# A change to a kernel

A Trainium2 kernel in raw Bass. Each change is traced through the code before it is run; then its result is given, and at the end why.

## The inputs

From the reference program:

~~~python
D_MODEL = 1024
BATCH = 1
SEQ = 512
DEPTH = 1
CHUNK = 64
PLE_DIM = 256
SB_HEADS = 8
SB_HEAD_DIM = 64
SB_WIDTH = SB_HEADS * SB_HEAD_DIM
SGU_GROUPS = 8
SGU_WIDTH = 512
SGU_GROUP_DIM = SGU_WIDTH // SGU_GROUPS
SGU_BLOCK = 128
QBLK = 128
N_EXPERTS = 32
TOP_K = 4
D_EXPERT = 1024
SWIGLU_ALPHA = 1.702
SWIGLU_LIMIT = 7.0
MOE_BLOCK = 128
EPS = 1e-6
SPLITS = (SB_WIDTH, SB_WIDTH, SB_WIDTH, SGU_WIDTH, SGU_WIDTH, D_MODEL, D_MODEL)
IN_COLS = sum(SPLITS)
kernel_name = 'hybrid_stickbreak_sgu_moe_block'
_drawn_inputs = setup_inputs
def setup_inputs(seed: int = 0) -> dict:
    key = jax.random.key(seed)
    ks = jax.random.split(key, 24)
    f32 = jnp.float32
    nrm = lambda k, shape, s: jax.random.normal(k, shape, f32) * s
    gain = lambda k, shape: 1.0 + 0.02 * jax.random.normal(k, shape, f32)
    return {
        'x': jax.random.normal(ks[0], (BATCH, SEQ, D_MODEL), f32),
        'p': jax.random.normal(ks[1], (DEPTH, BATCH, SEQ, PLE_DIM), f32),
        'g_mix': gain(ks[2], (DEPTH, D_MODEL)),
        'w_in': nrm(ks[3], (DEPTH, D_MODEL, IN_COLS), D_MODEL ** -0.5),
        'w_out_a': nrm(ks[4], (DEPTH, SB_WIDTH, D_MODEL), SB_WIDTH ** -0.5),
        'w_out_b': nrm(ks[5], (DEPTH, SGU_WIDTH, D_MODEL), SGU_WIDTH ** -0.5),
        'w_out': nrm(ks[6], (DEPTH, D_MODEL, D_MODEL), D_MODEL ** -0.5),
        'sgu_norm': gain(ks[7], (DEPTH, SGU_WIDTH)),
        'sgu_w': nrm(ks[8], (DEPTH, SGU_GROUPS, SGU_BLOCK, SGU_BLOCK), SGU_BLOCK ** -0.5),
        'sgu_b': 1.0 + 0.02 * jax.random.normal(ks[9], (DEPTH, SGU_GROUPS, SGU_BLOCK), f32),
        'g_moe': gain(ks[10], (DEPTH, D_MODEL)),
        'w_router': nrm(ks[11], (DEPTH, D_MODEL, N_EXPERTS), D_MODEL ** -0.5),
        'b_router': nrm(ks[12], (DEPTH, N_EXPERTS), 0.01),
        'w1': nrm(ks[13], (DEPTH, N_EXPERTS, D_MODEL, 2 * D_EXPERT), D_MODEL ** -0.5),
        'b1': nrm(ks[14], (DEPTH, N_EXPERTS, 2 * D_EXPERT), 0.02),
        'w2': nrm(ks[15], (DEPTH, N_EXPERTS, D_EXPERT, D_MODEL), D_EXPERT ** -0.5),
        'b2': nrm(ks[16], (DEPTH, N_EXPERTS, D_MODEL), 0.02),
        'g_ple': gain(ks[17], (DEPTH, D_MODEL)),
        'w_ple_gate': nrm(ks[18], (DEPTH, D_MODEL, D_MODEL), D_MODEL ** -0.5),
        'w_ple_proj': nrm(ks[19], (DEPTH, PLE_DIM, D_MODEL), PLE_DIM ** -0.5),
        'g_final': gain(ks[20], (D_MODEL,)),
    }
def setup_inputs(seed=0):
    import zlib
    import numpy as np
    out = dict(_drawn_inputs(seed))
    spreads = {}
    factors = {'b1': 6.145, 'b2': 7.048, 'g_ple': 45.33, 'g_final': 8.691}
    for name, (base, spread) in spreads.items():
        noise = np.random.default_rng([zlib.crc32(name.encode()), seed]).standard_normal(out[name].shape)
        drawn = base * np.exp(spread * noise) if base else spread * noise
        out[name] = jnp.asarray(drawn.astype(out[name].dtype))
    for name, factor in factors.items():
        out[name] = (out[name] * factor).astype(out[name].dtype)
    return out
~~~

## The kernel

This version passes the check below. Parts that the changes do not touch are left out, as marked.

~~~python
from contextlib import ExitStack
import concourse.bass as bass
from concourse import mybir
ALU = mybir.AluOpType
ACT = mybir.ActivationFunctionType
F32 = mybir.dt.float32
BF16 = mybir.dt.bfloat16
I32 = mybir.dt.int32
U32 = mybir.dt.uint32
AX_X = mybir.AxisListType.X
P = 128
EPS = 1e-6
SWIGLU_ALPHA = 1.702
SWIGLU_LIMIT = 7.0
TOP_K = 4
SLOTS = 64
SGU_CHUNK = 64
def hybrid_block(nc, x, p, g_mix, w_in, w_out_a, w_out_b, w_out, sgu_norm, sgu_w, sgu_b, g_moe, w_router,
                 b_router, w1, b1, w2, b2, g_ple, w_ple_gate, w_ple_proj, g_final, out, dbg=None):
    T, D = x.shape[1], x.shape[2]
    NT = T // P
    KD = D // P
    WIDTH = w_out_a.shape[1]
    KW = WIDTH // P
    HD = 64
    HP = WIDTH // (2 * HD)
    GROUPS = sgu_w.shape[1]
    E = w_router.shape[2]
    DE = w2.shape[2]
    PLE = p.shape[3]
    KP = PLE // P
    MAX_BLOCKS = (E * (SLOTS - 1) + T * TOP_K) // SLOTS
    NG = MAX_BLOCKS + 1
    ROWS = T + SLOTS
    CH = KD * WIDTH
    assert CH == 4096 and D == 1024 and DE == 1024 and NT == 4 and E == 32
    with ExitStack() as ctx:
        def sb(name, shape, dt=F32):
            return ctx.enter_context(nc.sbuf_tensor(name, shape, dt))
        def sem(name):
            return ctx.enter_context(nc.semaphore(name))
        c_rows = nc.dram_tensor("c_rows", (T, D), F32).ap()
        acc_rows = nc.dram_tensor("acc_rows", (ROWS, D), F32).ap()
        pp_rows = nc.dram_tensor("pp_rows", (T, D), F32).ap()
        acc_halves = acc_rows.rearrange("r (h n) -> (r h) n", h=2)
        arena = sb("arena", [P, 11 * CH])
        def chunk(i, lo=0, n=CH):
            return arena[:, i * CH + lo:i * CH + lo + n]
# ... lines 49 to 66 left out
        ident = sb("ident", [P, P])
        tri = sb("tri", [P, P])
        neg1 = sb("neg1", [P, P])
# ... lines 70 to 72 left out
        xT = sb("xT", [P, KD, SLOTS])
        act_work = sb("act_work", [P, 3 * 512])
        glu, sig, lin = (act_work[:, 512 * i:512 * i + 512].rearrange("p (b n) -> p b n", b=2) for i in range(3))
        out_work = sb("out_work", [P, 2 * 512])
# ... lines 77 to 83 left out
        sgu_g_c = sb("sgu_g_c", [P, KW])
        sgu_b_bc = out_work[:, 0:512].rearrange("p (g t) -> p g t", g=GROUPS // 2)
        b_router_bc = sb("b_router_bc", [P, E])
        w_router_sb = sb("w_router_sb", [P, KD, E])
        small = sb("small", [P, 64])
        bn6 = sb("bn6", [P, NT, 6])
        bn2 = sb("bn2", [P, NT, 2])
        iota_i = sb("iota_i", [P, NG], I32)
        iota_f = sb("iota_f", [P, NG])
        tok1_f = sb("tok1_f", [P, NT])
        pad_c = sb("pad_c", [P, 2])
        pad_i = sb("pad_i", [P, 6], I32)
        tok_idx = sb("tok_idx", [P, NG], I32)
        dst_idx = sb("dst_idx", [P, NG], I32)
        gate_tab = sb("gate_tab", [P, NG])
        cum_i = sb("cum_i", [P, E + 1], I32)
        side_i = sb("side_i", [P, E + 1], I32)
        perm_i = sb("perm_i", [P, E + 1], I32)
        g_idx = sb("g_idx", [SLOTS, 1], I32)
        s_idx = sb("s_idx", [P, 1], I32)
        g_moe_bc = xg
        place_oh = out_work[:, :].rearrange("p (pos e) -> p pos e", e=E)
        place_v = act_work[:, 0:E * E].rearrange("p (pos e) -> p pos e", e=E)
        ATT = (NT + 3 + 2 + 1) * P
        att_e = [chunk(9, 0, ATT), chunk(9, ATT, ATT)]
        att_s = [chunk(9, 2 * ATT, ATT), act_work[:, 0:ATT]]
        cT = out_work[:, :].rearrange("p (k t) -> p k t", k=KD)
        route = chunk(9).rearrange("p (j n) -> p j n", j=NT * TOP_K)
        lg = sb("lg", [P, NT, E])
        top_v = sb("top_v", [P, NT, 8])
        top_i = sb("top_i", [P, NT, 8], U32)
        top_f = sb("top_f", [P, NT, 8])
        onehot = xT[:, :, :].rearrange("p k s -> p (k s)").rearrange("p (t k e) -> p t k e", t=NT, k=TOP_K)
        mask = sb("mask", [P, NT, E])
        mask_b = sb("mask_b", [P, NT, E], BF16)
        gates = sb("gates", [P, NT, TOP_K])
        gsum = sb("gsum", [P, NT])
        grec = sb("grec", [P, NT])
        nmax = sb("nmax", [P, NT])
        n_blk = sb("n_blk", [P, 2, E])
        cum_f = sb("cum_f", [P, E + 1])
        heavy = sb("heavy", [P, 6, E])
        n_heavy = sb("n_heavy", [P, 8])
        base64 = sb("base64", [P, E])
        zeros_e = sb("zeros_e", [P, E])
        posm = sb("posm", [P, NT, E])
        pos = sb("pos", [P, NT * TOP_K])
        pos_i = sb("pos_i", [P, 3, NT * TOP_K], I32)
        pos_f = lg[:, 0, 0:2 * NT * TOP_K].rearrange("p (a j) -> p a j", a=2)
        load_i = pos_i[:, :, :].rearrange("p a j -> p (a j)")[:, 0:E]
        tab_t = xT[:, 0:2, :]
        ps = ctx.enter_context(nc.psum_tensor("ps", [P, 8, 512], F32))
        s = {n: sem(n) for n in (
            "small_in", "g_bc_in", "wm_in", "bias_in", "x_again", "const_dve", "const_pool", "ident_ok",
            "sq_done", "rms_ok", "sqrt_done", "xn_ok", "xT_tr", "aT_act", "aT_dve", "wm_tr", "wmT_ok",
            "unit_done", "evac_act", "evac_dve", "z_done", "tri_done",
            "abs_ok", "ln_ok", "exp_ok", "sp_ok", "sp_masked", "w_ok", "w_masked",
            "ln_stats", "ln_std", "vs_ok", "ob_ok", "ob_tmp", "merged_ok", "oa_ok",
            "h_ok", "h_sq", "h_var", "h_std", "c_ok", "c_tr", "cT_ok", "logit_done", "c_written", "acc_done",
            "top_ok", "gexp_ok", "mask_ok", "rank_done", "route_ok", "table_done", "tables_ok",
            "dve_step", "act_step", "pool_step", "bias_ok",
            "tx_done", "xg_in", "xT_ok", "hA_done", "hB_done", "glu_ok", "sig_ok", "act_ok",
            "tA_done", "actT_ok", "mm2lo_done", "y_done", "y_ok", "y_free", "sel_ok", "moe_step", "tx_turn", "dma_turn", "load_turn",
            "p_in", "p_tr", "pT_ok", "pp_done", "pp_ok", "pp_written", "pp_in", "t_sq", "t_var", "t_std", "t_rec",
            "h_tr", "hT_act", "hT_dve",
            "pg_done", "pg_sig", "h2_ok", "f_sq", "f_var", "f_std", "out_ok", "out_written",
        )}
        w1_in = [sem(f"w1_in_{j}") for j in range(4)]
        w2lo_in = [sem(f"w2lo_in_{j}") for j in range(2)]
# ... lines 153 to 155 left out
        GROUP_BUF = {"q": 2, "k": 3, "v": 6, "vs": 7, "u": 2, "ga0": 3, "ga1": 6, "gb0": 7, "gb1": 2,
                     "woa": 3, "wob": 2, "wo0": 7, "wo1": 6}
        LOAD_ORDER = ["q", "k", "v", "vs", "u", "ga0", "ga1", "gb0", "gb1", "woa", "wo1", "wo0", "wob"]
        COLS = {"q": 0, "k": 1, "v": 2, "u": 3, "vs": 4, "ga0": 5, "ga1": 6, "gb0": 7, "gb1": 8}
# ... lines 160 to 162 left out
        PER = len(fill) // HP // 2
# ... lines 164 to 175 left out
        MIX_UNITS = len(units)
        units += [("wo", j) for j in range(2 * NT)]
        ON_ACT = ("q", "v", "vs", "u", "ga0", "ga1", "gb0", "gb1", "out")
# ... lines 179 to 184 left out
        def unit_bank(u):
            return ps[:, 6 + (unit_no[u] - 1) % 2, :]
# ... lines 187 to 196 left out
        def tr_bank(t):
            return 6 * (t % 2)
        def logit_ps(t):
            return ps[:, 3 if t == NT - 1 else 2, t * E:(t + 1) * E]
        def ring_wait(eng, g):
            eng.wait_ge(ring_in[GROUP_BUF[g]], ring_count[g])
        OFF = {0: 0, 1: 512, 3: 896, 2: 1024}
        w_in_v = w_in[0].rearrange("(k p) n -> p k n", p=P)
        def ring_view(g, k=KD):
            return chunk(GROUP_BUF[g]).rearrange("p (k n) -> p k n", k=k)
# ... lines 207 to 210 left out
        wproj = chunk(10, 0, 2048).rearrange("p (k n) -> p k n", k=KP)
        p_sb = chunk(10, 2048, 1024).rearrange("p (t c) -> p t c", t=NT)
        pT = chunk(10, 3072, 1024).rearrange("p (k t) -> p k t", k=KP)
# ... lines 214 to 225 left out
        def _(sp):
# ... lines 227 to 232 left out
            for j in range(GROUPS):
                sp.dma_start(sgu_b_bc[64 * (j % 2):64 * (j % 2) + 64, j // 2, :],
                             sgu_b[0, j:j + 1, :].to_broadcast([64, P])).then_inc(s["small_in"], 16)
            sp.dma_start(b_router_bc[:], b_router[0:1, :].to_broadcast([P, E])).then_inc(s["small_in"], 16)
            sp.dma_start(w_router_sb[:], w_router[0].rearrange("(k p) e -> p k e", p=P)).then_inc(s["small_in"], 16)
            sp.dma_start(wm_raw, sgu_w[0].rearrange("g t s -> t g s")).then_inc(s["wm_in"], 16)
# ... lines 239 to 251 left out
            for g in LOAD_ORDER[:4]:
                load_group(g)
            sp.dma_start(g_moe_bc[:], g_moe[0:1, :].to_broadcast([P, D])).then_inc(s["g_bc_in"], 16)
            for i in range(3):
                sp.dma_start(bias_f32[32 * i:32 * i + 32, 0:2 * DE], b1[0]).then_inc(s["bias_in"], 16)
# ... lines 257 to 263 left out
            sp.wait_ge(s["ob_ok"], GROUPS // 2)
            sp.dma_start(wproj, w_ple_proj[0].rearrange("(k p) n -> p k n", p=P)).then_inc(s["p_in"], 16)
            sp.dma_start(p_sb, p[0, 0].rearrange("(t p) d -> p t d", p=P)).then_inc(s["p_in"], 16)
            def arrival(j, n):
                if j < 8:
                    return w1_in[j % 4], 16 * (2 * n + j // 4 + 1)
                return (w2lo_in if j < 10 else w2hi_in)[j % 2], 16 * (n + 1)
            def load_piece(j, e, side):
                k = slice(2 * (j % 4), 2 * (j % 4) + 2)
                if j < 8:
                    dst = w1_buf[:, side, j // 4, k, :]
                    src = w1_v[:, e, k, DE * (j // 4):DE * (j // 4 + 1)]
                else:
                    h2 = slice(2 * (j % 2), 2 * (j % 2) + 2)
                    dst = w2lo_buf[:, side, h2, :] if j < 10 else w2hi_buf[:, h2, :]
                    src = w2_v[:, e, 2 * (j - 8):2 * (j - 8) + 2, :]
                sp.dma_start(dst, src).then_inc(arrival(j, 0)[0], 16)
            def load_first(js, e):
                for i, j in enumerate(js):
                    if i >= 3:
                        sp.wait_ge(*arrival(js[i - 3], e))
                    load_piece(j, e, e)
# ... lines 286 to 291 left out
            load_first(range(6), 1)
            sp.wait_ge(s["pp_ok"], NT)
            sp.dma_start(pp_rows.rearrange("(t p) n -> p t n", p=P), pp_out).then_inc(s["pp_written"], 16)
            sp.wait_ge(s["pp_written"], 16)
            sp.wait_ge(s["tables_ok"], 1)
            sp.wait_ge(s["xg_in"], 16)
            load_first(range(6, 10), 1)
# ... lines 299 to 301 left out
            with sp.Fori(2, E) as pos_:
# ... lines 303 to 306 left out
                AT = 4
# ... lines 308 to 329 left out
            wg_v = w_ple_gate[0].rearrange("(k p) n -> p k n", p=P)
            sp.wait_ge(s["hA_done"], nb)
            sp.dma_start(wg[:, :, 0:512], wg_v[:, :, 0:512]).then_inc(wg_in[0], 16)
            sp.wait_ge(s["acc_done"], 16 * (NT + 1) + nb * 16)
            for t in range(NT):
                sp.dma_start(hf[:, t, :], acc_rows[t * P:(t + 1) * P, :]).then_inc(acc_in[t], 16)
                if t == 1:
                    sp.dma_start(wg[:, :, 512:], wg_v[:, :, 512:]).then_inc(wg_in[1], 16)
            sp.dma_start(gf_bc, g_final.rearrange("(a d) -> a d", a=1).to_broadcast([P, D])).then_inc(s["pp_in"], 16)
            sp.dma_start(pp, pp_rows.rearrange("(t p) n -> p t n", p=P)).then_inc(s["pp_in"], 16)
            for t in range(NT):
# ... lines 341 to 346 left out
        def _(pe):
            def wait_unit_bank(u):
                n = unit_no[u]
                if n > 2:
                    e, c = evac_of[units[n - 3]]
                    pe.wait_ge(s[e], c)
# ... lines 353 to 364 left out
            def product_T(u, w, j, rhs, nk):
                for k in range(nk):
                    last = pe.matmul(unit_bank(u), w[:, k, j * P:(j + 1) * P], rhs[:, k, :],
                                     start=(k == 0), stop=(k == nk - 1))
                return last
# ... lines 370 to 454 left out
            def c_transposes(t):
                pe.wait_ge(s["c_ok"], t + 1)
                for k in range(KD):
                    last = pe.transpose(ps[:, k // 4, (k % 4) * P:(k % 4 + 1) * P], xs[:, t, k * P:(k + 1) * P],
                                        ident[:, :])
                last.then_inc(s["c_tr"], 1)
            def logits(t):
                pe.wait_ge(s["cT_ok"], t + 1)
                for k in range(KD):
                    last = pe.matmul(logit_ps(t), cT[:, k, :], w_router_sb[:, k, :],
                                     start=(k == 0), stop=(k == KD - 1))
                last.then_inc(s["logit_done"], 1)
# ... lines 467 to 481 left out
            pe.wait_ge(s["h_ok"], 2 * NT)
            for k in range(KP):
                for t in range(NT):
                    last = pe.transpose(ps[:, 6 + k, t * P:(t + 1) * P], p_sb[:, t, k * P:(k + 1) * P], ident[:, :])
            last.then_inc(s["p_tr"], 1)
            logits(3)
            pe.wait_ge(s["mask_ok"], 2)
            for t in range(NT):
                for t2 in range(t + 1):
                    pe.matmul(ps[:, 2, t * E:(t + 1) * E], (upper_b if t2 == t else ones_b)[:, :], mask_b[:, t2, :],
                              start=(t2 == 0), stop=(t2 == t))
            for t in range(NT):
                last = pe.matmul(ps[:, 2, NT * E:(NT + 1) * E], ones_b[:, :], mask_b[:, t, :],
                                 start=(t == 0), stop=(t == NT - 1))
            last.then_inc(s["rank_done"], 1)
            pe.wait_ge(s["pT_ok"], 1)
            for t in range(NT):
                if t > 1:
                    pe.wait_ge(s["pp_ok"], t - 1)
                for n in range(2):
                    for k in range(KP):
                        last = pe.matmul(ps[:, 4 + 2 * (t % 2) + n, :], pT[:, k, t * P:(t + 1) * P],
                                         wproj[:, k, n * 512:(n + 1) * 512], start=(k == 0), stop=(k == KP - 1))
                last.then_inc(s["pp_done"], 1)
            for j in range(NT * TOP_K):
                if j % TOP_K == 0:
                    pe.wait_ge(s["route_ok"], j // TOP_K + 1)
                last = pe.matmul(ps[:, 0, 0:2 * NG], route[:, j, 0:P], route[:, j, P:P + 2 * NG],
                                 start=(j == 0), stop=(j == NT * TOP_K - 1))
            last.then_inc(s["table_done"], 1)
            def x_transposes():
                for k in range(KD):
                    last = pe.transpose(ps[:, 3, k * SLOTS:(k + 1) * SLOTS], xg[0:SLOTS, k * P:(k + 1) * P],
                                        ident[0:SLOTS, 0:SLOTS])
                last.then_inc(s["tx_done"], 1)
            def act_transposes(g, b):
                pe.wait_ge(s["act_ok"], 2 * g + b + 1)
                for c in range(2):
                    last = pe.transpose(ps[:, 4 + b, c * P:(c + 1) * P], glu[:, b, c * P:(c + 1) * P], ident[:, :])
                last.then_inc(s["tA_done"], 1)
            pe.wait_ge(s["xg_in"], 16)
            x_transposes()
            def experts_block(g, e, n_load, side):
                pe.wait_ge(s["sel_ok"], e + 1)
                pe.wait_ge(s["xT_ok"], g + 1)
                for b in range(2):
# ... lines 528 to 531 left out
                    for k in range(KD):
# ... lines 533 to 536 left out
                        for half in range(2):
                            last = pe.matmul(ps[64 * half:64 * half + 64, b, :], xT[:, k, :],
                                             w1_buf[:, side, b, k, 512 * half:512 * half + 512],
                                             start=False, stop=(k == KD - 1), skip_group_check=True)
                    last.then_inc(s["hA_done" if b == 0 else "hB_done"], 1)
                pe.wait_ge(s["xg_in"], 16 * g + 32)
                pe.sem_inc(s["tx_turn"], 1)
# ... lines 544 to 549 left out
                for b in range(2):
                    pe.wait_ge(s["actT_ok"], 2 * g + b + 1)
                    w2 = (w2lo_buf[:, side], w2hi_buf)[b]
                    for k in range(4):
# ... lines 554 to 560 left out
                        for half in range(2):
                            last = pe.matmul(ps[64 * half:64 * half + 64, 2, :],
                                             actT[:, b, k % 2, 64 * (k // 2):64 * (k // 2) + 64],
                                             w2[:, k, 512 * half:512 * half + 512],
                                             start=False, stop=(b == 1 and k == 3), skip_group_check=True)
                    last.then_inc(s["mm2lo_done" if b == 0 else "y_done"], 1)
            with pe.Fori(0, E) as e:
                first = pe.value_load(cum_i[0:1, bass.ds(e, 1)], min_val=0, max_val=MAX_BLOCKS)
# ... lines 569 to 577 left out
            def h_transposes(t):
                pe.wait_ge(acc_in[t], 16)
                if t > 1:
                    pe.wait_ge(s["hT_act"], t - 1)
                    pe.wait_ge(s["hT_dve"], t - 1)
                for k in range(KD):
                    last = pe.transpose(ps[:, tr_bank(t) + k // 4, (k % 4) * P:(k % 4 + 1) * P],
                                        hf[:, t, k * P:(k + 1) * P], ident[:, :])
                last.then_inc(s["h_tr"], 1)
            def gate(t):
                pe.wait_ge(s["hT_act"], t + 1)
                pe.wait_ge(s["hT_dve"], t + 1)
                for n in range(2):
                    if t == 0:
                        pe.wait_ge(wg_in[n], 16)
                    if t:
                        pe.wait_ge(s["pg_sig"], 2 * (t - 1) + n + 1)
                    for k in range(KD):
                        last = pe.matmul(ps[:, 2 + n, :], hT[t][:, k, :], wg[:, k, n * 512:(n + 1) * 512],
                                         start=(k == 0), stop=(k == KD - 1))
                    last.then_inc(s["pg_done"], 1)
# ... lines 599 to 604 left out
        def _(act):
# ... lines 606 to 657 left out
            def square_h(t):
                act.wait_ge(s["h_ok"], 2 * (t + 1))
                act.activation(ps[:, 4:6, :].rearrange("p b n -> p (b n)"), h[:, t, :], ACT.Square,
                               accum_out=small[:, 20 + t:21 + t]).then_inc(s["h_sq"], 1)
                act.wait_ge(s["h_var"], t + 1)
                act.activation(small[:, 28 + t:29 + t], small[:, 24 + t:25 + t], ACT.Sqrt).then_inc(s["h_std"], 1)
            def cT_copy(t):
                act.wait_ge(s["c_tr"], t + 1)
                act.activation(cT[:, :, :].rearrange("p k t -> p (k t)"), ps[:, 0:2, :].rearrange("p b n -> p (b n)"),
                               ACT.Copy).then_inc(s["cT_ok"], 1)
# ... lines 668 to 678 left out
            for t in range(NT):
                if t in (0, NT - 1):
                    act.wait_ge(s["top_ok"], 1 + t // (NT - 1))
                last = act.activation(gates[:, t, :], top_v[:, t, 0:TOP_K], ACT.Exp, bias=nmax[:, t:t + 1],
                                      accum_out=gsum[:, t:t + 1])
            last.then_inc(s["gexp_ok"], 1)
            for t in range(NT):
                act.wait_ge(s["pp_done"], t + 1)
                act.activation(pp_out[:, t, :], ps[:, 4 + 2 * (t % 2):6 + 2 * (t % 2), :].rearrange("p b n -> p (b n)"),
                               ACT.Copy).then_inc(s["pp_ok"], 1)
            def x_copy():
                act.activation(xT[:, :, :].rearrange("p k s -> p (k s)"), ps[:, 3, :], ACT.Copy).then_inc(s["xT_ok"], 1)
            act.wait_ge(s["tx_done"], 1)
            x_copy()
# ... lines 693 to 703 left out
            def hT_copy(t):
                act.wait_ge(s["h_tr"], t + 1)
                for k in range(KD // 2):
                    last = act.activation(hT[t][:, k, :], ps[:, tr_bank(t), k * P:(k + 1) * P], ACT.Copy,
                                          scale=g_ple_c[:, k:k + 1])
                last.then_inc(s["hT_act"], 1)
# ... lines 710 to 736 left out
        def _(dve):
            done = [0]
            def link(ins):
                done[0] += 1
                ins.then_inc(s["dve_step"], 1)
                dve.wait_ge(s["dve_step"], done[0])
            link(dve.memset(zeros_e[:], 0.0))
            for t in range(NT):
# ... lines 745 to 749 left out
                dve.tensor_scalar(xs[:, t, :], xs[:, t, :], small[:, 16 + t:17 + t], None,
                                  ALU.mult).then_inc(s["xn_ok"], 1)
            dve.wait_ge(s["small_in"], 16 * (5 + GROUPS))
            dve.wait_ge(s["xT_tr"], 1)
            for k in range(1, KD, 2):
                dve.tensor_scalar(aT[:, k, :], ps[:, k, :], g_mix_c[:, k:k + 1], None, ALU.mult).then_inc(s["aT_dve"], 1)
            dve.wait_ge(s["wm_tr"], 1)
            link(dve.tensor_copy(wmT[:, :, :].rearrange("p g t -> p (g t)"),
# ... lines 758 to 782 left out
            def sigmoid(u):
                g, j = u
                e, c = evac_of[u]
                dve.wait_ge(s[e], c)
                gt = (gateA if g[1] == "a" else gateB)[:, 4 * int(g[2]) + j, :]
                link(dve.tensor_scalar(gt, gt, 1.0, None, ALU.add))
                link(dve.reciprocal(gt, gt))
            for kind, a in pe_plan:
# ... lines 791 to 794 left out
                elif kind == "unit" and a == ("vs", 3):
                    dve.wait_ge(s["evac_act"], evac_of[a][1])
                    for t in range(NT):
                        link(dve.bn_stats(bn6[:, t, :], vs[:, t, :]))
                        link(dve.bn_aggr(bn2[:, t, :], bn6[:, t, :]))
                    dve.tensor_scalar(small[:, 8:12], bn2[:, :, 1], EPS, None, ALU.add).then_inc(s["ln_stats"], 1)
                elif kind == "ln":
                    dve.wait_ge(s["ln_std"], 1)
                    link(dve.reciprocal(small[:, 56:60], small[:, 12:16]))
                    for t in range(NT):
                        dve.tensor_scalar(vs[:, t, :], vs[:, t, :], bn2[:, t, 0:1], small[:, 56 + t:57 + t],
                                          ALU.subtract, ALU.mult).then_inc(s["vs_ok"], 1)
                elif kind == "z":
                    zs = [ps[:, 3 * i:3 * i + 3, :].rearrange("p b n -> p (b n)")[:, 0:ATT] for i in range(2)]
                    for i in range(2):
                        dve.wait_ge(s["ln_ok"], 2 * a + i + 1)
                        dve.scalar_tensor_tensor(out=att_s[i], in0=zs[i], scalar=0.0, in1=att_e[i],
                                                 op0=ALU.max, op1=ALU.add).then_inc(s["sp_ok"], 1)
            dve.wait_ge(s["x_again"], 16 * NT)
            dve.wait_ge(s["g_bc_in"], 16)
            for t in range(NT):
# ... lines 816 to 827 left out
                dve.scalar_tensor_tensor(out=xs[:, t, :], in0=h[:, t, :], scalar=small[:, 60 + t % 2:61 + t % 2],
                                         in1=g_moe_bc[:, :], op0=ALU.mult, op1=ALU.mult).then_inc(s["c_ok"], 1)
            dve.wait_ge(s["const_pool"], 1)
            link(dve.tensor_copy(iota_f[:, :], iota_i[:, :]))
            for ts in (range(NT - 1), range(NT - 1, NT)):
# ... lines 833 to 839 left out
                link(last)
                dve.tensor_scalar(nmax[:, sl], top_v[:, sl, 0], -1.0, None, ALU.mult).then_inc(s["top_ok"], 1)
                for t in ts:
                    last = dve.max_index(top_i[:, t, :], top_v[:, t, :], lg[:, t, :])
                link(last)
                link(dve.tensor_copy(top_f[:, sl, :], top_i[:, sl, :]))
                for t in ts:
                    last = dve.tensor_tensor(onehot[:, t, :, :],
                                             top_f[:, t, 0:TOP_K].unsqueeze(2).to_broadcast([P, TOP_K, E]),
                                             iota_f[:, 0:E].unsqueeze(1).to_broadcast([P, TOP_K, E]), ALU.is_equal)
                link(last)
                for t in ts:
                    last = dve.tensor_reduce(mask[:, t, :], onehot[:, t, :, :].rearrange("p k e -> p e k"), AX_X,
                                             ALU.add)
                link(last)
                dve.tensor_copy(mask_b[:, sl, :], mask[:, sl, :]).then_inc(s["mask_ok"], 1)
            dve.wait_ge(s["gexp_ok"], 1)
            link(dve.reciprocal(grec[:, :], gsum[:, :]))
            link(dve.tensor_tensor(gates[:, :, :], gates[:, :, :], grec[:, :].unsqueeze(2).to_broadcast([P, NT, TOP_K]),
                                   ALU.mult))
            dve.wait_ge(s["rank_done"], 1)
            cnt = ps[:, 2, NT * E:(NT + 1) * E]
            link(dve.tensor_scalar(n_blk[:, 1, :], cnt, float(SLOTS), 1.0, ALU.is_gt, ALU.add))
            for j in range(2, T // SLOTS):
                link(dve.scalar_tensor_tensor(out=n_blk[:, j % 2, :], in0=cnt, scalar=float(SLOTS * j),
                                              in1=n_blk[:, (j - 1) % 2, :], op0=ALU.is_gt, op1=ALU.add))
            nb = n_blk[:, (T // SLOTS - 1) % 2, :]
            N2 = E - 2
            hv, cnt_h, hi_n, lo_n, t0, t1 = (heavy[:, i, 2:E] for i in range(6))
            n_h, n_l, n_m, x_h, x_h1 = (n_heavy[:, i:i + 1] for i in range(5))
            link(dve.tensor_scalar(hv, nb[:, 2:E], 1.0, None, ALU.is_gt))
            link(dve.tensor_tensor_scan(cnt_h, zeros_e[:, 2:E], hv, 0.0, ALU.add, ALU.add))
            dve.tensor_copy(n_h, heavy[:, 1, E - 1:E])
            link(dve.tensor_scalar(n_l, heavy[:, 1, E - 1:E], -1.0, float(N2), ALU.mult, ALU.add))
            link(dve.tensor_tensor(n_m, n_h, n_l, ALU.min))
            link(dve.tensor_tensor(x_h, n_h, n_m, ALU.subtract))
            dve.tensor_scalar(x_h1, x_h, -1.0, None, ALU.add)
            dve.tensor_tensor(hi_n, cnt_h, hv, ALU.subtract)
            dve.tensor_tensor(heavy[:, 4, 0:1], nb[:, 1:2], nb[:, 0:1], ALU.is_lt)
            link(dve.tensor_tensor(heavy[:, 4, 1:2], nb[:, 1:2], nb[:, 0:1], ALU.is_ge))
            link(dve.tensor_tensor(lo_n, iota_f[:, 0:N2], hi_n, ALU.subtract))
            dve.tensor_scalar(t0, hi_n, x_h1, 0.0, ALU.subtract, ALU.max)
            link(dve.tensor_scalar(t1, lo_n, n_m, None, ALU.min))
            dve.tensor_tensor(t0, t0, hi_n, ALU.add)
            link(dve.scalar_tensor_tensor(out=t1, in0=t1, scalar=x_h, in1=lo_n, op0=ALU.add, op1=ALU.add))
            link(dve.tensor_tensor(t0, t0, t1, ALU.subtract))
            link(dve.tensor_tensor(t0, t0, hv, ALU.mult))
            place = heavy[:, 4, :]
            link(dve.scalar_tensor_tensor(out=t0, in0=t0, scalar=2.0, in1=t1, op0=ALU.add, op1=ALU.add))
            link(dve.tensor_tensor(place_oh, place.unsqueeze(1).to_broadcast([P, E, E]),
                                   iota_f[:, 0:E].unsqueeze(2).to_broadcast([P, E, E]), ALU.is_equal))
            link(dve.tensor_tensor(place_v, place_oh, nb.unsqueeze(1).to_broadcast([P, E, E]), ALU.mult))
            link(dve.tensor_reduce(heavy[:, 2, :], place_v, AX_X, ALU.add))
            link(dve.memset(cum_f[:, 0:1], 0.0))
            link(dve.tensor_tensor_scan(cum_f[:, 1:E + 1], zeros_e[:, :], heavy[:, 2, :], 0.0, ALU.add, ALU.add))
            link(dve.tensor_copy(cum_i[:, :], cum_f[:, :]))
            link(dve.scalar_tensor_tensor(out=place_v, in0=place_oh, scalar=float(SLOTS),
                                          in1=cum_f[:, 0:E].unsqueeze(2).to_broadcast([P, E, E]),
                                          op0=ALU.mult, op1=ALU.mult))
            link(dve.tensor_reduce(base64[:, :], place_v.rearrange("p pos e -> p e pos"), AX_X, ALU.add))
            link(dve.tensor_tensor(posm[:, :, :], ps[:, 2, 0:NT * E].rearrange("p (t e) -> p t e", t=NT),
                                   base64[:, :].unsqueeze(1).to_broadcast([P, NT, E]), ALU.add))
            dve.wait_ge(s["c_written"], 16 * NT)
            for t in range(NT):
                last = dve.tensor_tensor(onehot[:, t, :, :], onehot[:, t, :, :],
                                         posm[:, t, :].unsqueeze(1).to_broadcast([P, TOP_K, E]), ALU.mult)
            link(last)
            link(dve.tensor_reduce(pos[:, :], onehot[:, :, :, :].rearrange("p t k e -> p (t k) e"), AX_X, ALU.add))
            link(dve.tensor_copy(pos_i[:, 0, :], pos[:, :]))
            link(dve.tensor_scalar(pos_i[:, 1, :], pos_i[:, 0, :], 6, None, ALU.arith_shift_right))
            link(dve.tensor_scalar(pos_i[:, 2, :], pos_i[:, 0, :], SLOTS - 1, None, ALU.bitwise_and))
            link(dve.tensor_copy(pos_f[:, :, :], pos_i[:, 1:3, :]))
            for t in range(NT):
                ks = slice(TOP_K * t, TOP_K * t + TOP_K)
                shape = [P, TOP_K, NG]
                io = iota_f[:, :].unsqueeze(1).to_broadcast(shape)
                hot = route[:, ks, P:P + NG]
                for d in range(2):
                    dve.tensor_tensor(route[:, ks, SLOTS * d:SLOTS * d + SLOTS], io,
                                      pos_f[:, 1, ks].unsqueeze(2).to_broadcast(shape), ALU.is_equal)
                link(dve.tensor_tensor(hot, io, pos_f[:, 0, ks].unsqueeze(2).to_broadcast(shape), ALU.is_equal))
                link(dve.tensor_tensor(route[:, ks, P + NG:P + 2 * NG], hot,
                                       gates[:, t, :].unsqueeze(2).to_broadcast(shape), ALU.mult))
                dve.tensor_scalar(hot, hot, tok1_f[:, t:t + 1], None, ALU.mult).then_inc(s["route_ok"], 1)
            link(dve.tensor_tensor(place_v, place_oh, iota_f[:, 0:E].unsqueeze(1).to_broadcast([P, E, E]), ALU.mult))
            link(dve.tensor_reduce(heavy[:, 3, :], place_v, AX_X, ALU.add))
            link(dve.tensor_scalar(cum_f[:, :], iota_f[:, 0:E + 1], heavy[:, 3, 0:1], None, ALU.add))
            link(dve.tensor_copy(side_i[:, :], cum_f[:, :]))
            link(dve.tensor_scalar(side_i[:, :], side_i[:, :], 1, None, ALU.bitwise_and))
            dve.tensor_copy(load_i[:, 2:E], iota_i[:, 2:E])
            dve.tensor_copy(load_i[:, 0:2], heavy[:, 3, 0:2])
            link(dve.memset(perm_i[:, E:E + 1], 0))
            link(dve.tensor_copy(perm_i[:, 0:E], heavy[:, 3, :]))
            dve.wait_ge(s["table_done"], 1)
            tab = ps[:, 0, 0:NG]
            dve.tensor_scalar(tok_idx[:, :], tab, -1.0, 0.0, ALU.add, ALU.max)
            dve.tensor_copy(gate_tab[:, :], ps[:, 0, NG:2 * NG])
            dve.tensor_scalar(tab_t[:, 0, :], tab, 0.0, pad_c[:, 0:1], ALU.is_equal, ALU.mult)
            link(dve.tensor_scalar(tab_t[:, 1, :], tab, 2.0, pad_c[:, 1:2], ALU.mult, ALU.add))
            link(dve.tensor_tensor(dst_idx[:, :], tab_t[:, 0, :], tab_t[:, 1, :], ALU.add))
            dve.sem_inc(s["tables_ok"], 1)
            dve.sem_inc(s["y_ok"], 1)
            STEPS = 10
            def experts_block(g):
                for b in range(2):
                    hh = ps[:, b, :].rearrange("p (n two) -> p n two", two=2)
                    dve.wait_ge(s["hA_done" if b == 0 else "hB_done"], g + 1)
                    dve.tensor_scalar(glu[:, b, :], hh[:, :, 0], SWIGLU_LIMIT, None, ALU.min).then_inc(s["glu_ok"], 1)
                    dve.tensor_scalar(lin[:, b, :], hh[:, :, 1], SWIGLU_LIMIT, -SWIGLU_LIMIT, ALU.min,
                                      ALU.max).then_inc(s["moe_step"], 1)
                    dve.wait_ge(s["sig_ok"], 2 * g + b + 1)
                    dve.tensor_tensor(glu[:, b, :], glu[:, b, :], sig[:, b, :], ALU.mult).then_inc(s["moe_step"], 1)
                    dve.wait_ge(s["moe_step"], 4 * g + 2 * b + 2)
                    dve.scalar_tensor_tensor(out=glu[:, b, :], in0=lin[:, b, :], scalar=1.0, in1=glu[:, b, :],
                                             op0=ALU.add, op1=ALU.mult).then_inc(s["act_ok"], 1)
                dve.wait_ge(s["y_done"], g + 1)
                dve.wait_ge(s["acc_done"], 16 * g + 16 * (NT + 1))
                dve.tensor_scalar(y_sb[:, :], ps[:, 2, :], gate_tab[:, bass.ds(g, 1)], None,
                                  ALU.mult).then_inc(s["y_ok"], 1)
            def selector(e):
                side = dve.value_load(side_i[0:1, bass.ds(e, 1)], min_val=0, max_val=1)
                expert = dve.value_load(perm_i[0:1, bass.ds(e, 1)], min_val=0, max_val=E - 1)
                dve.tensor_copy(sel_cur[:, bass.ds(side, 1), :].rearrange("p o s -> p (o s)"),
                                sel_sb[:, bass.ds(expert, 1)].to_broadcast([96, SLOTS])).then_inc(s["sel_ok"], 1)
            selector(0)
            with dve.Fori(0, E) as e:
# ... lines 966 to 970 left out
            def hT_copy(t):
                dve.wait_ge(s["h_tr"], t + 1)
                for k in range(KD // 2, KD):
                    last = dve.tensor_scalar(hT[t][:, k, :], ps[:, tr_bank(t) + 1, (k % 4) * P:(k % 4 + 1) * P],
                                             g_ple_c[:, k:k + 1], None, ALU.mult)
                last.then_inc(s["hT_dve"], 1)
# ... lines 977 to 983 left out
            for t in range(NT):
# ... lines 985 to 999 left out
                for n in range(2):
                    sl = slice(512 * n, 512 * n + 512)
                    dve.scalar_tensor_tensor(out=outs_sb[:, t, sl], in0=hf[:, t, sl], scalar=small[:, 63:64],
                                             in1=gf_bc[:, sl], op0=ALU.mult, op1=ALU.mult).then_inc(s["out_ok"], 1)
        @block.gpsimd
        def _(pool):
            done = [0]
            def link(ins):
                done[0] += 1
                ins.then_inc(s["pool_step"], 1)
                pool.wait_ge(s["pool_step"], done[0])
# ... lines 1011 to 1042 left out
            pool.sem_inc(s["bias_ok"], 1)
            pool.dma_start(acc_rows[T:ROWS, :], x[0, 0:SLOTS, :]).then_inc(s["acc_done"], 16)
            def mask_diagonals(a):
                for t in range(NT):
                    d = a[:, OFF[t]:OFF[t] + P]
                    last = pool.affine_select(out=d, in_=d, pattern=[[1, P]], compare_op=ALU.is_gt, fill=0.0,
                                              base=0, channel_multiplier=-1)
                return last
            for hp in range(HP):
                for i in range(2):
# ... lines 1053 to 1057 left out
            for t in range(NT):
                pool.wait_ge(s["h_ok"], 2 * (t + 1))
                pool.dma_start(acc_rows[t * P:(t + 1) * P, :], h[:, t, :]).then_inc(s["acc_done"], 16)
                pool.wait_ge(s["c_ok"], t + 1)
                pool.dma_start(c_rows[t * P:(t + 1) * P, :], xs[:, t, :]).then_inc(s["c_written"], 16)
            def gather():
                pool.indirect_dma_start(out=xg[0:SLOTS, :], out_offset=None, in_=c_rows,
                                        in_offset=bass.IndirectOffsetOnAxis(ap=g_idx[:, 0:1], axis=0),
                                        ).then_inc(s["xg_in"], 16)
            pool.wait_ge(s["tables_ok"], 1)
            link(pool.tensor_copy(g_idx[:, :], tok_idx[0:SLOTS, 0:1]))
            pool.wait_ge(s["c_written"], 16 * NT)
            gather()
            base = done[0]
            def gather_next(g, n):
                pool.wait_ge(s["tx_done"], g + 1)
                pool.tensor_copy(g_idx[:, :], tok_idx[0:SLOTS, bass.ds(g + 1, 1)]).then_inc(s["pool_step"], 1)
                pool.wait_ge(s["pool_step"], base + n)
                pool.sem_inc(s["dma_turn"], 1)
                gather()
            def scatter(g, n):
                pool.wait_ge(s["acc_done"], 16 * g + 16 * (NT + 1))
                pool.tensor_copy(s_idx[:, :], dst_idx[:, bass.ds(g, 1)]).then_inc(s["pool_step"], 1)
                pool.wait_ge(s["pool_step"], base + n)
                pool.wait_ge(s["y_ok"], g + 2)
                pool.sem_inc(s["dma_turn"], 1)
                pool.indirect_dma_start(out=acc_halves, out_offset=bass.IndirectOffsetOnAxis(ap=s_idx[:, 0:1], axis=0),
                                        in_=y_sb[:, :], in_offset=None, compute_op=ALU.add).then_inc(s["acc_done"], 16)
            gather_next(0, 1)
            n_all = pool.value_load(cum_i[0:1, E:E + 1], min_val=E, max_val=MAX_BLOCKS)
            with pool.Fori(1, n_all) as g:
                gather_next(g, 2 * g)
                scatter(g - 1, 2 * g + 1)
            scatter(n_all - 1, 2 * n_all)
_INS = ["x", "p", "g_mix", "w_in", "w_out_a", "w_out_b", "w_out", "sgu_norm", "sgu_w", "sgu_b", "g_moe", "w_router",
        "b_router", "w1", "b1", "w2", "b2", "g_ple", "w_ple_gate", "w_ple_proj", "g_final"]
def kernel(**inputs):
# ... lines 1095 to 1100 left out
    for name in _INS:
        a = _np.ascontiguousarray(inputs[name])
        arrays[f"in_{name}_dram"] = a
        args.append(nc.dram_tensor(f"in_{name}_dram", a.shape, _mybir.dt.from_np(a.dtype), kind="ExternalInput").ap())
    shape = inputs["x"].shape
    args.append(nc.dram_tensor("out_0_dram", shape, _mybir.dt.float32, kind="ExternalOutput").ap())
# ... lines 1107 to 1110 left out
~~~

## The check

Each version is built for the chip and then run in the instruction-level simulator with its race detector on. The run must end, and the outputs must be finite and agree with the reference within bounds. A version can fail by a data race, a semaphore race, a deadlock, NaN or inf, wrong values, a read of memory that it has not written, or a refusal by the build. The simulator fills memory that was never written with NaN and refuses most reads of bytes that still belong to an earlier tile.

## Change 1, to the kernel above

~~~diff
--- before.py
+++ after.py
@@ -102,8 +102,8 @@
         g_idx = sb("g_idx", [SLOTS, 1], I32)
         s_idx = sb("s_idx", [P, 1], I32)
         g_moe_bc = xg
-        place_oh = out_work[:, :].rearrange("p (pos e) -> p pos e", e=E)
-        place_v = act_work[:, 0:E * E].rearrange("p (pos e) -> p pos e", e=E)
+        place_terms = out_work[:, 0:3 * E + 1]
+        place_col = out_work[:, 128:130]
         ATT = (NT + 3 + 2 + 1) * P
         att_e = [chunk(9, 0, ATT), chunk(9, ATT, ATT)]
         att_s = [chunk(9, 2 * ATT, ATT), act_work[:, 0:ATT]]
@@ -124,7 +124,6 @@
         cum_f = sb("cum_f", [P, E + 1])
         heavy = sb("heavy", [P, 6, E])
         n_heavy = sb("n_heavy", [P, 8])
-        base64 = sb("base64", [P, E])
         zeros_e = sb("zeros_e", [P, E])
         posm = sb("posm", [P, NT, E])
         pos = sb("pos", [P, NT * TOP_K])
@@ -133,6 +132,7 @@
         load_i = pos_i[:, :, :].rearrange("p a j -> p (a j)")[:, 0:E]
         tab_t = xT[:, 0:2, :]
         ps = ctx.enter_context(nc.psum_tensor("ps", [P, 8, 512], F32))
+        place_sums = ps[:, 1, 0:3 * E + 1]
         s = {n: sem(n) for n in (
             "small_in", "g_bc_in", "wm_in", "bias_in", "x_again", "const_dve", "const_pool", "ident_ok",
             "sq_done", "rms_ok", "sqrt_done", "xn_ok", "xT_tr", "aT_act", "aT_dve", "wm_tr", "wmT_ok",
@@ -140,7 +140,7 @@
             "abs_ok", "ln_ok", "exp_ok", "sp_ok", "sp_masked", "w_ok", "w_masked",
             "ln_stats", "ln_std", "vs_ok", "ob_ok", "ob_tmp", "merged_ok", "oa_ok",
             "h_ok", "h_sq", "h_var", "h_std", "c_ok", "c_tr", "cT_ok", "logit_done", "c_written", "acc_done",
-            "top_ok", "gexp_ok", "mask_ok", "rank_done", "route_ok", "table_done", "tables_ok",
+            "top_ok", "gexp_ok", "mask_ok", "rank_done", "route_ok", "place_ok", "place_done", "table_done", "first_ok", "tables_ok",
             "dve_step", "act_step", "pool_step", "bias_ok",
             "tx_done", "xg_in", "xT_ok", "hA_done", "hB_done", "glu_ok", "sig_ok", "act_ok",
             "tA_done", "actT_ok", "mm2lo_done", "y_done", "y_ok", "y_free", "sel_ok", "moe_step", "tx_turn", "dma_turn", "load_turn",
@@ -494,21 +494,35 @@
                 last = pe.matmul(ps[:, 2, NT * E:(NT + 1) * E], ones_b[:, :], mask_b[:, t, :],
                                  start=(t == 0), stop=(t == NT - 1))
             last.then_inc(s["rank_done"], 1)
+            def projection(t, n):
+                if n == 0 and t > 1:
+                    pe.wait_ge(s["pp_ok"], t - 1)
+                for k in range(KP):
+                    last = pe.matmul(ps[:, 4 + 2 * (t % 2) + n, :], pT[:, k, t * P:(t + 1) * P],
+                                     wproj[:, k, n * 512:(n + 1) * 512], start=(k == 0), stop=(k == KP - 1))
+                if n == 1:
+                    last.then_inc(s["pp_done"], 1)
+            def table(t):
+                pe.wait_ge(s["route_ok"], t + 1)
+                for j in range(TOP_K * t, TOP_K * t + TOP_K):
+                    last = pe.matmul(ps[:, 0, 0:2 * NG], route[:, j, 0:P], route[:, j, P:P + 2 * NG],
+                                     start=(j == 0), stop=(j == NT * TOP_K - 1))
+                return last
             pe.wait_ge(s["pT_ok"], 1)
-            for t in range(NT):
-                if t > 1:
-                    pe.wait_ge(s["pp_ok"], t - 1)
-                for n in range(2):
-                    for k in range(KP):
-                        last = pe.matmul(ps[:, 4 + 2 * (t % 2) + n, :], pT[:, k, t * P:(t + 1) * P],
-                                         wproj[:, k, n * 512:(n + 1) * 512], start=(k == 0), stop=(k == KP - 1))
-                last.then_inc(s["pp_done"], 1)
-            for j in range(NT * TOP_K):
-                if j % TOP_K == 0:
-                    pe.wait_ge(s["route_ok"], j // TOP_K + 1)
-                last = pe.matmul(ps[:, 0, 0:2 * NG], route[:, j, 0:P], route[:, j, P:P + 2 * NG],
-                                 start=(j == 0), stop=(j == NT * TOP_K - 1))
-            last.then_inc(s["table_done"], 1)
+            projection(0, 0)
+            projection(0, 1)
+            projection(1, 0)
+            pe.wait_ge(s["place_ok"], 1)
+            pe.matmul(place_sums, neg1[0:E, :], place_terms[0:E, :], start=True, stop=True).then_inc(s["place_done"], 1)
+            projection(1, 1)
+            projection(2, 0)
+            projection(2, 1)
+            table(0)
+            projection(3, 0)
+            table(1)
+            projection(3, 1)
+            table(2)
+            table(3).then_inc(s["table_done"], 1)
             def x_transposes():
                 for k in range(KD):
                     last = pe.transpose(ps[:, 3, k * SLOTS:(k + 1) * SLOTS], xg[0:SLOTS, k * P:(k + 1) * P],
@@ -857,13 +871,14 @@
             link(dve.reciprocal(grec[:, :], gsum[:, :]))
             link(dve.tensor_tensor(gates[:, :, :], gates[:, :, :], grec[:, :].unsqueeze(2).to_broadcast([P, NT, TOP_K]),
                                    ALU.mult))
+            place, nb = mask[:, 0, :], mask[:, 1, :]
             dve.wait_ge(s["rank_done"], 1)
             cnt = ps[:, 2, NT * E:(NT + 1) * E]
             link(dve.tensor_scalar(n_blk[:, 1, :], cnt, float(SLOTS), 1.0, ALU.is_gt, ALU.add))
             for j in range(2, T // SLOTS):
-                link(dve.scalar_tensor_tensor(out=n_blk[:, j % 2, :], in0=cnt, scalar=float(SLOTS * j),
-                                              in1=n_blk[:, (j - 1) % 2, :], op0=ALU.is_gt, op1=ALU.add))
-            nb = n_blk[:, (T // SLOTS - 1) % 2, :]
+                link(dve.scalar_tensor_tensor(out=nb if j == T // SLOTS - 1 else n_blk[:, j % 2, :], in0=cnt,
+                                              scalar=float(SLOTS * j), in1=n_blk[:, (j - 1) % 2, :],
+                                              op0=ALU.is_gt, op1=ALU.add))
             N2 = E - 2
             hv, cnt_h, hi_n, lo_n, t0, t1 = (heavy[:, i, 2:E] for i in range(6))
             n_h, n_l, n_m, x_h, x_h1 = (n_heavy[:, i:i + 1] for i in range(5))
@@ -875,8 +890,8 @@
             link(dve.tensor_tensor(x_h, n_h, n_m, ALU.subtract))
             dve.tensor_scalar(x_h1, x_h, -1.0, None, ALU.add)
             dve.tensor_tensor(hi_n, cnt_h, hv, ALU.subtract)
-            dve.tensor_tensor(heavy[:, 4, 0:1], nb[:, 1:2], nb[:, 0:1], ALU.is_lt)
-            link(dve.tensor_tensor(heavy[:, 4, 1:2], nb[:, 1:2], nb[:, 0:1], ALU.is_ge))
+            dve.tensor_tensor(place[:, 0:1], nb[:, 1:2], nb[:, 0:1], ALU.is_lt)
+            link(dve.tensor_tensor(place[:, 1:2], nb[:, 1:2], nb[:, 0:1], ALU.is_ge))
             link(dve.tensor_tensor(lo_n, iota_f[:, 0:N2], hi_n, ALU.subtract))
             dve.tensor_scalar(t0, hi_n, x_h1, 0.0, ALU.subtract, ALU.max)
             link(dve.tensor_scalar(t1, lo_n, n_m, None, ALU.min))
@@ -884,21 +899,20 @@
             link(dve.scalar_tensor_tensor(out=t1, in0=t1, scalar=x_h, in1=lo_n, op0=ALU.add, op1=ALU.add))
             link(dve.tensor_tensor(t0, t0, t1, ALU.subtract))
             link(dve.tensor_tensor(t0, t0, hv, ALU.mult))
-            place = heavy[:, 4, :]
-            link(dve.scalar_tensor_tensor(out=t0, in0=t0, scalar=2.0, in1=t1, op0=ALU.add, op1=ALU.add))
-            link(dve.tensor_tensor(place_oh, place.unsqueeze(1).to_broadcast([P, E, E]),
-                                   iota_f[:, 0:E].unsqueeze(2).to_broadcast([P, E, E]), ALU.is_equal))
-            link(dve.tensor_tensor(place_v, place_oh, nb.unsqueeze(1).to_broadcast([P, E, E]), ALU.mult))
-            link(dve.tensor_reduce(heavy[:, 2, :], place_v, AX_X, ALU.add))
-            link(dve.memset(cum_f[:, 0:1], 0.0))
-            link(dve.tensor_tensor_scan(cum_f[:, 1:E + 1], zeros_e[:, :], heavy[:, 2, :], 0.0, ALU.add, ALU.add))
-            link(dve.tensor_copy(cum_i[:, :], cum_f[:, :]))
-            link(dve.scalar_tensor_tensor(out=place_v, in0=place_oh, scalar=float(SLOTS),
-                                          in1=cum_f[:, 0:E].unsqueeze(2).to_broadcast([P, E, E]),
-                                          op0=ALU.mult, op1=ALU.mult))
-            link(dve.tensor_reduce(base64[:, :], place_v.rearrange("p pos e -> p e pos"), AX_X, ALU.add))
+            link(dve.scalar_tensor_tensor(out=place[:, 2:E], in0=t0, scalar=2.0, in1=t1, op0=ALU.add, op1=ALU.add))
+            link(dve.tensor_tensor(mask[:, 2:4, :], mask[:, 0:2, :], ident[:, 0:E].unsqueeze(1).to_broadcast([P, 2, E]),
+                                   ALU.mult))
+            link(dve.tensor_reduce(place_col, mask[:, 2:4, :], AX_X, ALU.add))
+            p_place, p_blocks = place_col[:, 0:1], place_col[:, 1:2]
+            dve.tensor_scalar(place_terms[:, 0:E], place, p_place, p_blocks, ALU.is_gt, ALU.mult)
+            dve.tensor_scalar(place_terms[:, E:2 * E + 1], iota_f[:, 0:E + 1], p_place, p_blocks, ALU.is_gt, ALU.mult)
+            link(dve.tensor_scalar(place_terms[:, 2 * E + 1:3 * E + 1], iota_f[:, 0:E], p_place, tok1_f[:, 0:1],
+                                   ALU.is_equal, ALU.mult))
+            dve.sem_inc(s["place_ok"], 1)
+            dve.wait_ge(s["place_done"], 1)
+            link(dve.tensor_scalar(mask[:, 2, :], place_sums[:, 0:E], -float(SLOTS), None, ALU.mult))
             link(dve.tensor_tensor(posm[:, :, :], ps[:, 2, 0:NT * E].rearrange("p (t e) -> p t e", t=NT),
-                                   base64[:, :].unsqueeze(1).to_broadcast([P, NT, E]), ALU.add))
+                                   mask[:, 2, :].unsqueeze(1).to_broadcast([P, NT, E]), ALU.add))
             dve.wait_ge(s["c_written"], 16 * NT)
             for t in range(NT):
                 last = dve.tensor_tensor(onehot[:, t, :, :], onehot[:, t, :, :],
@@ -921,17 +935,17 @@
                 link(dve.tensor_tensor(route[:, ks, P + NG:P + 2 * NG], hot,
                                        gates[:, t, :].unsqueeze(2).to_broadcast(shape), ALU.mult))
                 dve.tensor_scalar(hot, hot, tok1_f[:, t:t + 1], None, ALU.mult).then_inc(s["route_ok"], 1)
-            link(dve.tensor_tensor(place_v, place_oh, iota_f[:, 0:E].unsqueeze(1).to_broadcast([P, E, E]), ALU.mult))
-            link(dve.tensor_reduce(heavy[:, 3, :], place_v, AX_X, ALU.add))
-            link(dve.tensor_scalar(cum_f[:, :], iota_f[:, 0:E + 1], heavy[:, 3, 0:1], None, ALU.add))
-            link(dve.tensor_copy(side_i[:, :], cum_f[:, :]))
+            dve.tensor_scalar(cum_i[:, :], place_sums[:, E:2 * E + 1], -1.0, None, ALU.mult)
+            link(dve.tensor_scalar(cum_f[:, 0:E], place_sums[:, 2 * E + 1:3 * E + 1], -1.0, -1.0, ALU.mult, ALU.add))
+            link(dve.tensor_scalar(side_i[:, :], iota_f[:, 0:E + 1], cum_f[:, 0:1], None, ALU.add))
             link(dve.tensor_scalar(side_i[:, :], side_i[:, :], 1, None, ALU.bitwise_and))
             dve.tensor_copy(load_i[:, 2:E], iota_i[:, 2:E])
-            dve.tensor_copy(load_i[:, 0:2], heavy[:, 3, 0:2])
-            link(dve.memset(perm_i[:, E:E + 1], 0))
-            link(dve.tensor_copy(perm_i[:, 0:E], heavy[:, 3, :]))
+            dve.tensor_copy(load_i[:, 0:2], cum_f[:, 0:2])
+            dve.memset(perm_i[:, E:E + 1], 0)
+            dve.tensor_copy(perm_i[:, 0:E], cum_f[:, 0:E])
             dve.wait_ge(s["table_done"], 1)
             tab = ps[:, 0, 0:NG]
+            dve.tensor_scalar(g_idx[:, :], ps[0:SLOTS, 0, 0:1], -1.0, 0.0, ALU.add, ALU.max).then_inc(s["first_ok"], 1)
             dve.tensor_scalar(tok_idx[:, :], tab, -1.0, 0.0, ALU.add, ALU.max)
             dve.tensor_copy(gate_tab[:, :], ps[:, 0, NG:2 * NG])
             dve.tensor_scalar(tab_t[:, 0, :], tab, 0.0, pad_c[:, 0:1], ALU.is_equal, ALU.mult)
@@ -1064,10 +1078,10 @@
                 pool.indirect_dma_start(out=xg[0:SLOTS, :], out_offset=None, in_=c_rows,
                                         in_offset=bass.IndirectOffsetOnAxis(ap=g_idx[:, 0:1], axis=0),
                                         ).then_inc(s["xg_in"], 16)
+            pool.wait_ge(s["c_written"], 16 * NT)
+            pool.wait_ge(s["first_ok"], 1)
+            gather()
             pool.wait_ge(s["tables_ok"], 1)
-            link(pool.tensor_copy(g_idx[:, :], tok_idx[0:SLOTS, 0:1]))
-            pool.wait_ge(s["c_written"], 16 * NT)
-            gather()
             base = done[0]
             def gather_next(g, n):
                 pool.wait_ge(s["tx_done"], g + 1)
~~~

### Trace

1. Hunks in order.
- H1: `place_oh`, `place_v` go; `place_terms` = `out_work[:, 0:97]`, `place_col` = `out_work[:, 128:130]`.
- H2: `base64` removed.
- H3: `place_sums` = PSUM bank 1, columns 0:97.
- H4: semaphores `place_ok`, `place_done`, `first_ok`.
- H5 (PE): projections (banks 4 to 7) interleaved with the place matmul (bank 1) and `table(t)` (bank 0).
- H6 to H8 (DVE): `place`, `nb` move into `mask[:, 0]`, `mask[:, 1]`; diagonal pick; three terms; `mask[:, 2]` holds the base.
- H9 (DVE): `cum_i`, `cum_f`, `side_i`, `load_i`, `perm_i` come from `place_sums`; two `link`s dropped; DVE writes `g_idx`.
- H10 (Pool): first gather waits on `c_written`, `first_ok`; the `link` copy is removed.

2. Does writing `out_work` hit `cT`, its alias? `logits(3)` reads `cT` before the rank matmuls, and matmuls complete in program order per the Trainium skill's "TensorE: Matmul & The Clock Gate". DVE writes `place_col` after `dve.wait_ge(s["rank_done"], 1)`. ACT's `cT_copy(3)` is ordered by `cT_ok` before `logits(3)`. Columns 0:97 and 128:130 are disjoint.

3. Is `mask` free for reuse? Its last reader is `tensor_copy(mask_b, mask).then_inc(mask_ok)`. PE waits `mask_ok` 2 and reads only `mask_b`, then raises `rank_done`, which DVE waits on before the first write to `nb`. That chain covers the write-after-read.

4. The `nb` loop: j=2 writes `n_blk[:,0]`, j=3 `n_blk[:,1]`, j=6 `n_blk[:,0]`, j=7 reads `n_blk[:, 0]` and writes `nb`; each is linked. `place[:, 0:1]` is unlinked, but the next DVE instruction is linked, and `place[:, 2:E]` is linked before the `mask[:, 0:2]` read. All 64 columns read are written.

5. Values. `mask[:, 2:4] = mask[:, 0:2] * ident[:, 0:E]`, reduced over e, gives on partition p<32 the pair (place[p], nb[p]), zero above.
- Term 1, column e: (place[e] > place[p]) * nb[p]. Summed over p, it is the blocks placed before expert e; `neg1` negates it, and `-SLOTS` gives +64 times that. This equals old `base64`.
- Term 2, column i in 0..32: (i > place[p]) * nb[p], giving cum[i], cum[0]=0, cum[32]=total.
- Term 3: (i == place[p]) * tok1[p]. `tok1_f[:, t]` is token+1, as `tok_idx = tab - 1` implies, so column 0 is p+1; `* -1 + -1` gives the expert at position i. The writers of `neg1` and `tok1_f` are left out.
- `iota_f` has NG = (32*63+2048)//64 + 1 = 64 columns, enough for 33.
- Matmul: lhsT `neg1[0:32, :]`, rhs [32, 97], output [128, 97] fp32 within one bank, both operands starting at partition 0. Two fp32 pointer scalars share a dtype.

6. Is `place_terms` complete when PE reads it? Two writes are unlinked, the third is linked, then `dve.sem_inc(s["place_ok"], 1)`. The `link` wait holds the sequencer until the third completes, and DVE's queue is a strict FIFO. `place_col` was linked before its pointer use.

7. Bank 1. Last earlier reader: `cT_copy(3)`, ordered by `cT_ok` before `logits(3)`. DVE reads after `place_done`. Meanwhile PE writes banks 7, 4, 5, 0, 6: never bank 1. The `posm` read of bank 2 meets no PE write. The H9 reads of bank 1 run beside `table` on bank 0. The next write to bank 1 is PE's `experts_block`, behind `sel_ok`, an increment on a later DVE instruction.

8. PE order and deadlock. (0,0) bank 4, (0,1) bank 5 raises `pp_done` 1, (1,0) bank 6, place matmul, (1,1) bank 7 raises 2. (2,0) waits `pp_ok` 1, (2,1) raises 3, (3,0) waits `pp_ok` 2, (3,1) raises 4. `place_ok` needs only `rank_done` and `gexp_ok`, both earlier. `route_ok` needs `place_done`, raised before `table(0)`. No cycle. The table group j=0..15 stays alone in bank 0, `start` only at j=0; `start=True` on banks 6 and 7 clears only those banks' bits.

9. H9 chain. `cum_i` is unlinked, followed by the linked `cum_f`; `side_i` reads `cum_f[:, 0:1]` after that link and writes int32 from an exact small fp32 sum. `perm_i[:, E:E+1]` and `perm_i[:, 0:E]` are disjoint and both unlinked now. Their DVE reader is `value_load` in `selector(0)`, after `link(dve.tensor_tensor(dst_idx...))`, a later instruction on the in-order queue whose completion is awaited. Other engines read after `tables_ok`, which follows that link. `cum_f[:, E]` is no longer written, and no printed line reads it. `load_i` aliases `pos_i`, last read by the linked `pos_f` copy.

10. The first gather. `g_idx` is written from `ps[0:64, 0, 0:1]` after `table_done`, and `first_ok` sits on that instruction; Pool waits on it and on `c_written` 64. `base = done[0]` drops by one along with the removed `link`, so `base + n` still matches `pool_step`. `gather_next(0)` rewrites `g_idx` after `tables_ok` and `tx_done` 1, which follows `xg_in` 16. `xg` aliases `g_moe_bc`, whose readers raised `c_ok` before `c_written`.

11. Which ordering went with moving the gather ahead of `tables_ok`? Before, everything downstream of the gather came after `tables_ok`. Now: gather → `xg_in` 16 → PE `x_transposes()` → `tx_done` 1 → ACT `x_copy()`, which writes `xT[:, :, :]`. `tab_t = xT[:, 0:2, :]`. After the `first_ok` instruction DVE runs:
- `dve.tensor_scalar(tab_t[:, 0, :], tab, ...)`,
- `link(dve.tensor_scalar(tab_t[:, 1, :], ...))`,
- `link(dve.tensor_tensor(dst_idx[:, :], tab_t[:, 0, :], tab_t[:, 1, :], ALU.add))`.

ACT's last printed wait before `x_copy()` is `act.wait_ge(s["tx_done"], 1)`, directly before it; the nearest earlier ACT waits are `pp_done` and `top_ok`. PE's only wait between `table_done` and `x_transposes()` is `xg_in` 16. Pool's `tables_ok` wait now comes after the gather is issued. `first_ok` is raised before all three `tab_t` accesses, so no chain links them to `x_copy`. ACT's write to `xT` columns 0:128 is unordered against DVE's two writes and one read of the same bytes. The DMA latency makes DVE likely to finish first in time, but nothing enforces it.

12. Other effects of the early gather. `x_transposes` writes bank 3, last read as `logit_ps(3)` before `mask_ok` 2. `onehot`, also in `xT`, was last read before `route_ok`, which precedes `table_done` and `first_ok`. PE and SP `value_load` waits in the loops lie partly in left-out lines; PE's `value_load(cum_i...)` now follows only `xg_in` in printed lines, while `cum_i` is written unlinked but ahead of the `first_ok` instruction on DVE's queue. ACT's use of `cum_i` is left out.

13. Weighing. The arithmetic matches the old tables, PSUM banks stay apart, counts agree and no cycle forms. The missing edge in step 11 exists on every schedule: `x_copy` on ACT against `tab_t` on DVE in `xT[:, 0:2, :]`. A build refusal of the new operands is a lesser possibility. The forecast is a data race reported there, at the first `x_copy`.

Verdict before the run: it fails with a data race (chance of passing: 10 in 100).

### Result

The version failed with a data race.

~~~text
RaceCondition: Single-core race (core 0)
WRITE(xT) without proper synchronization with prior op READ(xT) which is DVE instruction #233, but this WRITE is only synchronized with DVE instructions through #228.
Prior Instruction I-2611 : DVE TensorTensor wait:S[dve_step]>=140 out=[dt.int32@dst_idx_set:[[64, 128], [1, 64]]] in=[dt.float32@xT_set:[[512, 128], [1, 64]], dt.float32@xT_set+64:[[512, 128], [1, 64]]] op=AluOpType.add  update:S[dve_step]++1
Current Instruction I-1995 : ACT Activation wait:S[tx_done]>=1 out=[dt.float32@xT_set:[[512, 128], [1, 512]]] in=[dt.float32@ps_set+1536:[[4096, 128], [1, 512]], 0, 1, 0] func=ActivationFunctionType.Copy  update:S[xT_ok]++1
~~~

## Trying a fix

Step 11 found it. The message's prior read, DVE #233 (I-2611), is the `dst_idx` add over `tab_t`; its WRITE, I-1995, is the first `x_copy`. ACT is covered only through #228, likely the `first_ok` instruction. ACT needs `tables_ok`, raised after that add's link.

~~~diff
--- before.py
+++ after.py
@@ -704,4 +704,5 @@
                 act.activation(xT[:, :, :].rearrange("p k s -> p (k s)"), ps[:, 3, :], ACT.Copy).then_inc(s["xT_ok"], 1)
             act.wait_ge(s["tx_done"], 1)
+            act.wait_ge(s["tables_ok"], 1)
             x_copy()
             n_all = act.value_load(cum_i[0:1, E:E + 1], min_val=1, max_val=MAX_BLOCKS)
~~~

The `tables_ok` increment follows the awaited `dst_idx` add, so both `tab_t` writes and its reads end before `x_copy`. DVE needs nothing from that copy to reach the increment, so no cycle forms, and no count or space changes. The early gather and transposes remain. The main risk is a second race, hidden so far, in the left-out loop lines that read the tables; a pass is much likelier. Chance of passing: 88 in 100.

The patched version passed the check.

The pass confirms that the wait on `tables_ok` closes the race and forms no deadlock; it was not run on a chip. The patch cures the fault. It gives up one overlap: the first `x_copy()` now waits for the tables, while the gather and `x_transposes()` stay early. Giving `tab_t` bytes outside `xT` would leave that copy free as well. The forecast's second race in left-out loop lines did not appear.

## Why change 1 failed

The rule comes from the Trainium skill's "Trainium Architecture — The Big Picture": engines run in parallel and only semaphores order them. In the original kernel Pool's `pool.wait_ge(s["tables_ok"], 1)` stood before the first `gather()`, and so protected `tab_t` too.

The missing order is real on a chip, where a late DVE would build `dst_idx` from activations; the gather DMA and eight transposes likely let DVE finish first (not run).

The trace in hindsight. Step 11 decided it: it followed the gather moved ahead of `tables_ok` down to `x_copy()` and found `tab_t` inside `xT`.

One sentence of step 9 is too wide: "Other engines read after `tables_ok`" does not hold for PE's `value_load` of `cum_i`, which in the printed lines now follows only `xg_in`, as step 12 notes. Nor did it hold for ACT's `value_load` of `cum_i`, a line that the fix's diff shows after `x_copy()`: before the patch its printed waits reached only `tx_done`. Both chains still start at `first_ok`, which DVE raises after the write of `cum_i` on its in-order queue.

Step 5 rested on left-out writers of `neg1` and `tok1_f`, inferring token+1 from `tok_idx`; step 12 rested partly on left-out loop lines. The run reached the simulator, so the build refusal of step 13 did not occur. The patched version adds one ACT wait and nothing else, so its pass settles, for the simulator only, the values of step 5, the unlinked writes of steps 6 and 9, and the doubt of step 12 about PE's read of `cum_i`, which the new wait does not touch.

To carry over. When a step is moved ahead of a semaphore wait to start earlier, follow everything downstream of it on the other engines, and check each buffer they read or write, with its aliases such as `tab_t` in `xT`, for an order that only the old wait gave.
